# A change to a kernel

A Trainium2 kernel in raw Bass. Each change is traced through the code before it is run; then its result is given, and at the end why.

## The inputs

From the reference program:

~~~python
D_MODEL = 2048
BATCH = 1
SEQ = 256
DEPTH = 1
GRID_W = 64
CTX_LEN = 256
EPS = 1e-6
N_MOD = 6
D_MIX = D_MODEL
D_FOURIER = D_MIX // 2
N_FOURIER_GROUPS = 4
FOURIER_GROUP = D_FOURIER // N_FOURIER_GROUPS
D_SSM = D_MIX - D_FOURIER
SSM_HEAD_DIM = 64
SSM_HEADS = D_SSM // SSM_HEAD_DIM
SSM_GROUPS = 2
SSM_STATE = 128
SSM_CONV = 3
SSM_CHUNK = 128
D_BC = SSM_GROUPS * SSM_STATE
D_XBC = D_SSM + 2 * D_BC
OFF_Z = D_FOURIER
OFF_XBC = OFF_Z + D_SSM
OFF_DT = OFF_XBC + D_XBC
D_IN_PROJ = OFF_DT + 2 * SSM_HEADS
PEER_HEADS = 8
PEER_TOPK = 16
PEER_N_KEYS = 128
PEER_EXPERTS = PEER_N_KEYS * PEER_N_KEYS
PEER_KEY_DIM = 128
PEER_HALF = PEER_KEY_DIM // 2
PEER_TOKEN_BLOCK = 128
kernel_name = 'fourier_ssd_peer_hybrid_dit'
~~~

The reference program's inputs, by name, type and shape:

~~~text
x: float32 [1, 256, 2048]
c: float32 [1, 2048]
ctx: float32 [1, 256, 2048]
c_ctx: float32 [2048]
w_mod: float32 [1, 2048, 12288]
b_mod: float32 [1, 12288]
g_pre_mix: float32 [1, 2048]
g_post_mix: float32 [1, 2048]
g_pre_ffn: float32 [1, 2048]
g_post_ffn: float32 [1, 2048]
w_in: float32 [1, 2048, 3616]
w_fmix: float32 [1, 4, 256, 256]
conv_w: float32 [1, 3, 1536]
conv_b: float32 [1, 1536]
dt_bias_f: float32 [1, 16]
dt_bias_b: float32 [1, 16]
a_log_f: float32 [1, 16]
a_log_b: float32 [1, 16]
d_skip_f: float32 [1, 16]
d_skip_b: float32 [1, 16]
ssm_norm_w: float32 [1, 1024]
w_out: float32 [1, 2048, 2048]
w_query: float32 [1, 2048, 1024]
sub_keys_1: float32 [1, 8, 128, 64]
sub_keys_2: float32 [1, 8, 128, 64]
expert_u: float32 [1, 16384, 2048]
expert_v: float32 [1, 16384, 2048]
~~~

## The kernel

This version passes the check below. Parts that the changes do not touch are left out, as marked.

~~~python
from contextlib import ExitStack
import concourse.bass as bass
from concourse import mybir
F32 = mybir.dt.float32
U32 = mybir.dt.uint32
ALU = mybir.AluOpType
ACT = mybir.ActivationFunctionType
AX = mybir.AxisListType
P = 128
D = 2048
KT = D // P
NQ = 512
EPS = 1e-6
HEADS, HD = 16, 64
OFF_XBC, OFF_DT = 2048, 3584
XBLK, BBLK, NBLK = 8, 10, 12
GROUPS = 4
NF = 129
PH = 8
TOPK = 16
NKEYS = 128
UNITS = 2 * PH
GR = 4
# ... lines 24 to 51 stand in the diff
C_C, C_CTX, C_BMOD, C_GPM, C_GQM, C_GPF, C_GQF, C_CW, C_CB, C_NW = 0, 16, 32, 128, 144, 160, 176, 192, 228, 240
NCOL = 248
K_ID, K_ONE, K_TU, K_TL, K_MF, K_MB = range(6)
NCST = 6
KIB = 256
RING = ([("in", OFF_XBC + n * NQ) for n in range(3)]
        + [("in", n * NQ) for n in range(4)]
# ... lines 59 to 66 left out
PIECES = 4
# ... lines 68 to 70 left out
LATE = 5
# ... lines 72 to 78 left out
KEYS_AFTER, PAIRS_AFTER = 1, 5
FIRST_KEYS_AFTER, FIRST_PAIRS_AFTER, FIRST_WEIGHTS_AFTER = 4, 9, 3
WEIGHTS_AFTER = 15
STATES = [(2, 0), (3, 0), (3, 1), (2, 1), (0, 0), (1, 1)]
# ... lines 83 to 89 stand in the diff
        arena = ctx.enter_context(nc.sbuf_tensor("arena", [P, 207 * KIB], F32))
        PS = ctx.enter_context(nc.psum_tensor("PS", [P, 8, NQ], F32))
        def sem(name):
            return ctx.enter_context(nc.semaphore(name))
        def at(kib, words):
            assert int(kib * KIB) + words <= 207 * KIB
            return arena[:, int(kib * KIB):int(kib * KIB) + words]
# ... lines 97 to 121 left out
        BT = at(156, 1024).rearrange("p (g t) -> p g t", g=2)
# ... lines 123 to 128 left out
        Grow = [at(96, D), at(104, D), at(170, D), at(80, D)]
        h2T = [at(80 + 8 * t, D).rearrange("p (k t) -> p k t", k=KT) for t in range(2)]
        keys = at(152, 2048).rearrange("p (h n) -> p h n", h=PH)
        qT = at(162, 2048).rearrange("p (h t) -> p h t", h=PH)
        scores = [at(k, 2048).rearrange("p (u n) -> p u n", u=PH) for k in (96, 170)]
# ... lines 134 to 154 stand in the diff
        modrow = [temp[:, 512 * i:512 * i + 512] for i in range(2)]
        s2pad = temp[:, 1032:1544].rearrange("p (k c) -> p k c", c=32)
        convin = [temp[:, 516 * i:516 * i + 516].rearrange("p (s t) -> p s t", s=2) for i in range(2)]
# ... lines 158 to 161 left out
        GT = temp[:, 3080:3592].rearrange("p (g c l) -> p g c l", g=2, c=2)
        rowsT, cumT = temp[:, 3840:3968], temp[:, 3968:4096]
# ... lines 164 to 172 stand in the diff
            used[0] += n
# ... lines 174 to 179 stand in the diff
        tailc, rowv = tails[:, 0:64].rearrange("p (v k) -> p v k", v=4), tails[:, 64:192]
        ssq, rstd = small(4), small(4)
        gsq, grs = small(4), small(4)
        ysq, yss = small(8), small(2)
        xsq, fsq, fss = small(2), small(8), small(2)
# ... lines 185 to 189 left out
        iota16, sel32 = fixed[:, 0:16], fixed[:, 16:48]
        iota128 = small(P)
# ... lines 192 to 196 left out
        v12 = exv[:, 0:32].rearrange("p (a k) -> p a k", a=2)
        i12 = exu[:, 32:64].rearrange("p (a k) -> p a k", a=2)
        i12f = exv[:, 64:96].rearrange("p (a k) -> p a k", a=2)
        pos = exu[:, 112:128]
        posh = exu[:, 128:160].rearrange("p (a k) -> p a k", a=2)
        ident, ones = cst[:, K_ID, :], cst[:, K_ONE, :]
# ... lines 203 to 241 left out
        dram_out, grow_in = sem("dram_out"), sem("grow_in")
        x1_ready, h2_ready = [sem(n) for n in (
            "x1_ready", "h2_ready")]
        h2T_ps, h2T_evac, q_ps, q_evac, keys_zero, sc_ps, sc_evac = [sem(n) for n in (
            "h2T_ps", "h2T_evac", "q_ps", "q_evac", "keys_zero", "sc_ps", "sc_evac")]
        u_in = [sem(f"u_in{s}") for s in range(NU)]
        v_in = [sem(f"v_in{s}") for s in range(V_SLOTS)]
        blk_done = sem("blk_done")
        right_added = sem("right_added")
        tile_in = [sem(f"tile_in{s}") for s in range(TILES)]
        slots_ps, slots_evac, oh1_ready, oh2_dve, oh2_ready = [sem(n) for n in (
            "slots_ps", "slots_evac", "oh1_ready", "oh2_dve", "oh2_ready")]
        g_ps, g_evac, tile_used, row_added = [sem(n) for n in (
            "g_ps", "g_evac", "tile_used", "row_added")]
        early_in = [sem(f"early_in{s}") for s in range(EARLY)]
        nmax_ready, eexp_ready, idx_ready, gate_ready = sem("nmax_ready"), sem("eexp_ready"), sem("idx_ready"), sem("gate_ready")
        u_used, v_used, coef_ready = sem("u_used"), sem("v_used"), sem("coef_ready")
        gelu_ready, coef_done, route_step = [sem(n) for n in (
            "gelu_ready", "coef_done", "route_step")]
        tailc_ready, dtpart_ready = sem("tailc_ready"), sem("dtpart_ready")
        fsq_ready, out_ready, out_done = [sem(n) for n in (
            "fsq_ready", "out_ready", "out_done")]
# ... lines 264 to 266 left out
            def step(ins):
                count[0] += 1
                ins.then_inc(order, 1)
                eng.wait_ge(order, count[0])
# ... lines 271 to 273 left out
        def _(sp):
# ... lines 275 to 323 left out
            def decay_load(i):
                c, d = divmod(i, 2)
                r0 = 64 * d + HEADS * c
                src = cum_dram[r0:r0 + HEADS, :].rearrange("h l -> (h l)").unsqueeze(0).to_broadcast([P, HEADS * P])
# ... lines 328 to 332 left out
            def grow_load(v):
                src = rows_dram[KT * v:KT * v + KT, :].rearrange("k p -> (k p)").unsqueeze(0).to_broadcast([P, D])
                sp.dma_start(Grow[v], src).then_inc(grow_in, 16)
# ... lines 336 to 368 left out
            sp.dma_start(keys[0:64, :, 0:NKEYS], k1t).then_inc(keys_in, 16)
            sp.dma_start(keys[64:P, :, NKEYS:2 * NKEYS], k2t).then_inc(keys_in, 16)
            for j in range(R_QUERY, len(RING)):
                ring_load(j)
            for t in range(2):
                sp.wait_ge(x1_ready, t + 1)
# ... lines 375 to 385 stand in the diff
                src = expert_v.rearrange("(a b) n -> a b n", b=NKEYS)[:, i, HALF:D]
# ... lines 387 to 397 stand in the diff
                sp.wait_ge(out_ready, i + 1)
                sp.dma_start(out[t * P:(t + 1) * P, part], x1row[t][:, part]).then_inc(out_done, 16)
            sp.wait_ge(out_done, 2 * PARTS * 16)
        @block.gpsimd
        def _(pool):
# ... lines 403 to 407 left out
            def tail_load(s, half, k, slots=tail_slot):
                src = w_mod[k * P:(k + 1) * P, half * 1024 + 4096:half * 1024 + 5120]
                nc.gpsimd.dma_start(slots[s], src).then_inc(tail_in[s], 16)
# ... lines 411 to 471 left out
            def gather_u(n):
                if n % TOPK == 0:
                    pool.wait_ge(idx_ready, n // TOPK + 1)
                if n < U_EARLY:
                    if n == EARLY - 1:
                        pool.wait_ge(h2_ready, 2)
                    if n >= EARLY:
                        pool.wait_ge(u_used, n - EARLY + 1)
                    gather(expert_u, early[n % EARLY], early_in[n % EARLY], n)
                    return
                if n == U_EARLY:
                    pool.wait_ge(q_ps, UNITS)
                if n >= U_EARLY + NU:
                    pool.wait_ge(u_used, n - NU + 1)
                s = (n - U_EARLY) % NU
                gather(expert_u, uslot[s], u_in[s], n)
            def gather_v(m):
                if m == 0:
                    pool.wait_ge(dram_out, 80)
                if m >= V_SLOTS:
                    pool.wait_ge(v_used, m - V_SLOTS + 1)
# ... lines 493 to 514 stand in the diff
                    gather(expert_u if kind == "u" else expert_v, slot, arrived, i)
            pool.wait_ge(col_ps, 8)
            for n in range(N_DENSE):
                gather_u(n)
                for m in V_AT[n]:
# ... lines 520 to 523 left out
        def _(act):
            step = chain(act, act_order)
            A = nc.scalar.activation
            act.wait_ge(small_in, 16 * N_SMALL)
            A(s2[:, :, 0], cols[:, C_C:C_C + KT], ACT.Silu).then_inc(s2_ready, 1)
            A(s2[:, :, 1], cols[:, C_CTX:C_CTX + KT], ACT.Silu).then_inc(s2_ready, 1)
# ... lines 530 to 673 left out
            def wo_out(n, t):
                act.wait_ge(wo_ps, OUT_ORDER.index((n, t)) + 1)
                ps = PS[:, (n % 2) * 2 + t, :]
                dst = yrow[t][:, n * NQ:(n + 1) * NQ]
# ... lines 678 to 707 left out
            def softmax_exp(u):
                p = u % 2
                act.wait_ge(nmax_ready, u + 1)
                A(eexp[p], tops[p], ACT.Exp, bias=nmax[:, p:p + 1], accum_out=esum[:, p:p + 1]).then_inc(eexp_ready, 1)
            h2T_out(0)
            for u in range(UNITS):
                t, h = divmod(u, PH)
                act.wait_ge(q_ps, u + 1)
                A(qT[:, h, t * P:(t + 1) * P], PS[:, 4 + u % 2, 0:P], ACT.Copy).then_inc(q_evac, 1)
# ... lines 717 to 721 left out
                    h2T_out(1)
                if u == EXP_AT:
# ... lines 724 to 757 stand in the diff
                A(diag_slot[m % DIAGS], ident, ACT.Copy, scale=coef[:, m:m + 1]).then_inc(coef_ready, 1)
            def unit(u):
                p = u % BUF
                for g in range(TOPK // GR):
                    act.wait_ge(u_used, u * TOPK + GR * (g + 1))
                    if g == 0:
                        act.wait_ge(gate_ready, u + 1)
                    A(gelu[:, p, GR * g:GR * g + GR], dots[:, p, GR * g:GR * g + GR], ACT.Gelu).then_inc(gelu_ready, 1)
                    act.wait_ge(gelu_ready, u * (TOPK // GR) + g + 1)
                    for j in range(GR * g, GR * g + GR):
# ... lines 768 to 797 stand in the diff
                A(squares[b], src, ACT.Square, accum_out=fsq[:, col:col + 1]).then_inc(fsq_ready, 1)
# ... lines 799 to 817 stand in the diff
            step = chain(dve, dve_order)
            V = nc.vector
            tt, stt, ts = V.tensor_tensor, V.scalar_tensor_tensor, V.tensor_scalar
            step(V.memset(s2pad, 0.0))
            step(V.memset(tails[:, 2 * KT:4 * KT], 0.0))
            dve.wait_ge(s2_ready, 2)
            V.tensor_copy(s2pad[:, :, 0:2], s2).then_inc(s2pad_ready, 1)
            def normalise(t):
                r = rstd[:, t:t + 1]
                dve.wait_ge(ssq_ready, t + 1)
                ts(r, ssq[:, t:t + 1], 1.0 / D, EPS, ALU.mult, ALU.add).then_inc(var_ready, 1)
# ... lines 829 to 847 left out
            def mod_columns(c):
                ks = slice(4 * (c % 4), 4 * (c % 4) + 4)
# ... lines 850 to 855 left out
            for c in range(4):
                mod_columns(c)
                ks = slice(4 * c, 4 * c + 4)
# ... lines 859 to 866 left out
            def tail_tiles(n0, n1):
                for n in range(n0, n1):
                    half, k = divmod(n, KT)
                    slot = n % (MORE_TAILS if half < 4 else TAILS)
                    times = n // MORE_TAILS + 1 if half < 4 else 4 * KT // MORE_TAILS + (n - 4 * KT) // TAILS + 1
                    if half >= 6:
                        slot = (n - 6 * KT) % LATE
# ... lines 874 to 1031 left out
            def yt_out(c):
                dve.wait_ge(yt_ps, c + 1)
                nw = cols[:, C_NW:C_NW + 8].unsqueeze(2).to_broadcast([P, 8, P])
                src = PS[:, 6 - 4 * c:8 - 4 * c, :].rearrange("p b (k t) -> p (b k) t", t=P)
# ... lines 1036 to 1061 left out
            def h2_make(t):
# ... lines 1063 to 1065 left out
                dve.wait_ge(grow_in, 48)
                step(stt(h2row[t], xrow[t], q, Grow[2], ALU.mult, ALU.mult))
                dve.wait_ge(grow_in, 32)
                tt(h2row[t], h2row[t], Grow[1], ALU.add).then_inc(h2_ready, 1)
# ... lines 1070 to 1073 left out
            go = chain(dve, route_step)
            def top16(vals, inds, src, cut):
                go(V.max(vals[:, 0:8], src))
                go(V.max_index(inds[:, 0:8], vals[:, 0:8], src))
                go(V.match_replace(cut, vals[:, 0:8], src, LOWEST))
                go(V.max(vals[:, 8:16], cut))
# ... lines 1080 to 1088 stand in the diff
                      v12[:, 1, :].unsqueeze(1).to_broadcast([P, TOPK, TOPK]), ALU.add))
            def pick_pairs(u):
                p, top = u % 2, tops[u % 2]
                top16(top, pos, cand, cand_cut)
# ... lines 1093 to 1104 stand in the diff
                    ts(idx_left[:, at_u], idx[:, at_u], 1, None, ALU.logical_shift_left).then_inc(idx_ready, 1)
                else:
                    stt(idx[:, at_u], e1, float(NKEYS), e2, ALU.mult, ALU.add).then_inc(idx_ready, 1)
            def weights(u):
                p = u % 2
                dve.wait_ge(eexp_ready, u + 1)
                go(V.reciprocal(esum[:, p:p + 1], esum[:, p:p + 1]))
                ts(gate[:, u % BUF, :], eexp[p], esum[:, p:p + 1], None, ALU.mult).then_inc(gate_ready, 1)
                dve.wait_ge(gate_ready, u + 1)
            def dot(n):
                u, j = divmod(n, TOPK)
                if n < U_EARLY:
                    rows = early[n % EARLY]
# ... lines 1118 to 1125 stand in the diff
                    dve.wait_ge(u_in[s], 16 * ((n - U_EARLY) // NU + 1))
# ... lines 1127 to 1154 stand in the diff
                a, c = acc, coef[:, m:m + 1]
                if m == BLK:
                    dve.wait_ge(g_ps, 2 * BATCHES)
                    ins = ts(a[:, 0:HALF], row, c, None, ALU.mult)
                elif m < N_DENSE:
                    ins = stt(a[:, 0:HALF], row, c, a[:, 0:HALF], ALU.mult, ALU.add)
# ... lines 1161 to 1178 stand in the diff
                    add_row(i, row[:, 0:HALF])
# ... lines 1180 to 1195 stand in the diff
                    part = slice(q * D // PARTS, (q + 1) * D // PARTS)
                    stt(x1row[blk][:, part], grown[blk][:, part], f, x1row[blk][:, part], ALU.mult, ALU.add).then_inc(out_ready, 1)
            pick_keys(0)
            x1_variance(1)
            pick_pairs(0)
            h2_make(1)
            for n in range(N_DENSE):
                dot(n)
                if n in weights_after:
                    weights(weights_after[n])
                if n in keys_after:
# ... lines 1207 to 1237 stand in the diff
            M = nc.tensor.matmul
            def ring_wait(j):
# ... lines 1240 to 1280 left out
            def xbc(b):
# ... lines 1282 to 1288 left out
                dst = PS[:, xbc_bank(b), 0:256 * ns]
# ... lines 1290 to 1552 left out
            def key_scores(u):
                t, h = divmod(u, PH)
                pe.wait_ge(q_evac, u + 1)
                if u >= 2:
                    pe.wait_ge(sc_evac, u - 1)
                if u == 0:
                    pe.wait_ge(rows_evac, 2)
                M(PS[:, 6 + u % 2, 0:256], qT[:, h, t * P:(t + 1) * P], keys[:, h, :], start=True, stop=True).then_inc(sc_ps, 1)
            h2_transposes(0)
            for u in range(UNITS):
# ... lines 1563 to 1565 left out
                if u != 1:
                    key_scores(max(u - 1, 0))
# ... lines 1568 to 1621 stand in the diff
                all_experts(i, 0)
                all_experts(i, 1).then_inc(tile_used, 1)
            for blk in range(2):
                for i in range(NKEYS - LAST_TILES, NKEYS):
                    pe.wait_ge(tile_in[i % TILES], 16 * (i // TILES + 1))
                    all_experts(i, blk)
# ... lines 1628 to 1630 left out
def _layout(i):
# ... lines 1632 to 1642 left out
    cols = np.concatenate([_columns(i["c"]), _columns(i["c_ctx"]), _columns(i["b_mod"]), _columns(i["g_pre_mix"]),
                           _columns(i["g_post_mix"]), _columns(i["g_pre_ffn"]), _columns(i["g_post_ffn"]),
                           conv_w, _columns(i["conv_b"]), _columns(i["ssm_norm_w"])], axis=1)
    rows = np.concatenate([np.asarray(i[k]).reshape(-1) for k in ("dt_bias_f", "dt_bias_b", "a_log_f", "a_log_b",
# ... lines 1647 to 1666 left out
~~~

## The check

Each version is built for the chip and then run in the instruction-level simulator with its race detector on. The run must end, and the outputs must be finite and agree with the reference within bounds. A version can fail by a data race, a semaphore race, a deadlock, NaN or inf, wrong values, a read of memory that it has not written, or a refusal by the build. The simulator fills memory that was never written with NaN and refuses most reads of bytes that still belong to an earlier tile.

## Change 1, to the kernel above

~~~diff
--- before.py
+++ after.py
@@ -24,28 +24,35 @@
 NU = 8
 EARLY = 5
 U_EARLY = 20
-BUF = 4
+BUF = 6
 PARTS = 4
 HALF = D // 2
 BLK = PH * TOPK
-DENSE = UNITS - 2
+DENSE = UNITS - 4
 N_DENSE = DENSE * TOPK
-SLOTS = [BLK, N_DENSE - BLK]
+LEFT = N_DENSE - BLK
 BATCH = 4
 BATCHES = P // BATCH
+STACKED = BATCHES // 2
 V_SLOTS = 4
 TILES = 4
 LAST_TILES = 4
-DIAGS = 5
-V_AT = {n: [m for m in range(BLK) if 20 + 203 * m // BLK == n] for n in range(N_DENSE)}
-H_AT, G_AT = [{n + 2 * b: b for b in range(BATCHES)} for n in (146, 150)]
-T_AT, T_MORE = 140, 216
-ITEMS = [x for i in range(2 * TOPK) for x in (("u", N_DENSE + i), ("pair", BLK + 2 * i))]
-ITEMS += [x for i in range(TOPK) for x in (("full", N_DENSE + 2 * i), ("full", N_DENSE + 2 * i + 1), ("pair", BLK + 4 * TOPK + 2 * i))]
-ACT_BATCHES = [b for b in range(BATCHES, 2 * BATCHES) if b % 4 == 3]
-N_RING = 4
-ROWS = [m for kind, i in ITEMS for m in {"u": [], "pair": [i, i + 1], "full": [i]}[kind]]
-GAIN_AT, CLOSE_AT = 100, 107
+DIAGS = 6
+V_EARLY = 112
+V_POS = [20 + 110 * m // 62 if m < 62 else 130 + 57 * (m - 62) // 50 for m in range(V_EARLY)]
+V_AT = {n: [m for m in range(V_EARLY) if V_POS[m] == n] for n in range(N_DENSE + 16)}
+OH2_AT, OH1_AT, OUT_AT, G_AT = [{n + 7 * b // 4: b for b in range(BATCHES)} for n in (130, 133, 135, 143)]
+T_AT, T_ACT, DUP_AT, T_MORE, T_MORE_ACT = 134, 130, 178, 188, 187
+ROUTE_AT = {16 + 49 * (r - 2) // 4: r for r in range(2, UNITS)}
+ITEMS = [x for i in range(8) for x in (("u", N_DENSE + 2 * i), ("u", N_DENSE + 2 * i + 1), ("pe", V_EARLY + 2 * i))]
+ITEMS += [("u", N_DENSE + 16 + i) for i in range(4)]
+ITEMS += [x for i in range(LEFT // 2) for x in (("pair", BLK + 2 * i), ("u", N_DENSE + 20 + i))]
+ITEMS += [("u", N_DENSE + 20 + LEFT // 2 + i) for i in range(44 - LEFT // 2)]
+ITEMS += [("full", N_DENSE + i) for i in range(4 * TOPK)]
+WIDE_ITEMS = 20
+RING_OF = [k % 5 if k < WIDE_ITEMS else (k - WIDE_ITEMS) % 4 for k in range(len(ITEMS))]
+ROWS = [m for kind, i in ITEMS for m in {"u": [], "pe": [], "pair": [i, i + 1], "full": [i]}[kind]]
+GAIN_AT, CLOSE_AT, RIGHT_AT = 132, len(ITEMS) - 16, len(ITEMS) - 8
 TAILS, MORE_TAILS = 4, 8
 MASKED = -1e30
 LOWEST = -3.0e38
@@ -83,7 +90,8 @@
 def xbc_bank(b):
     return b if b < AHEAD else 6 if b == AHEAD else b % 2
 def ring_count(k):
-    return 16 * U_EARLY // EARLY + sum(32 if kind == "pair" else 16 for kind, _ in ITEMS[k % N_RING:k + 1:N_RING])
+    mine = [j for j in range(k + 1) if RING_OF[j] == RING_OF[k]]
+    return 16 * U_EARLY // EARLY + sum(32 if ITEMS[j][0] in ("pe", "pair") else 16 for j in mine)
 def build(nc, x, ctx_in, w_mod, w_in, w_fmix, w_out, w_query, k1t, k2t, expert_u, expert_v,
           cols_in, rows_in, cst_in, dft_in, iota_in, out):
     with ExitStack() as ctx:
@@ -134,21 +142,22 @@
         uslot = [at(8 * s, D) for s in range(NU)]
         early = [at(k, D) for k in (112, 120, 128, 191, 104)]
         vslot = [at(64 + 4 * s, HALF) for s in range(V_SLOTS)]
-        bring = [at(k, D) for k in (152, 64, 72, 199)]
-        tile = [at(k, HALF) for k in (191, 195, 172, 178)]
+        bring = [at(k, D) for k in (152, 64, 72, 199, 170)]
+        tile = [at(k, HALF) for k in (172, 191, 195, 178)]
         acc = at(160, D)
         G = [at(k, P * P).rearrange("p (i t) -> p i t", i=P) for k in (80, 0)]
-        oh1, oh2 = [[at(k, BATCH * P).rearrange("p (t i) -> p t i", t=BATCH) for k in ks] for ks in ((160, 162), (164, 166, 168, 170))]
+        oh1, oh2 = [[at(k, BATCH * P).rearrange("p (t i) -> p t i", t=BATCH) for k in ks] for ks in ((191, 193, 195, 197), (160, 162, 164, 166, 168))]
         eT, coefT = at(180.5, 2 * P).rearrange("p (a t) -> p a t", a=2), at(181.5, P)
-        e_all = [at(k, 2 * BLK) for k in (204.5, 205.5)]
+        e_all = at(204.5, 4 * BLK).rearrange("p (a n) -> p a n", a=2)
+        e_twice = at(170, 4 * LEFT).rearrange("p (a s n) -> p a s n", a=2, s=2)
         coef, idx = at(185, 2 * BLK), at(186, 2 * BLK).bitcast(U32)
-        idx_left = at(182.75, N_DENSE).bitcast(U32)
+        idx_left = at(183.125, N_DENSE).bitcast(U32)
         x1row = [at(88 + 8 * t, D) for t in range(2)]
         squares = [at(104 + 4 * b, HALF) for b in range(4)]
         grown = [at(120 + 8 * b, D) for b in range(2)]
         x1_dram = nc.dram_tensor("x1_rows", (2 * P, D), F32, kind="Internal").ap()
         dft = at(178, 1536).rearrange("p (b m n) -> p b m n", b=2, m=3)
-        diag_slot = [at(178 + 0.5 * s, P) for s in range(DIAGS)]
+        diag_slot = [at(k, P) for k in (178, 178.5, 179, 179.5, 180, 187)]
         cst = at(184, NCST * P).rearrange("p (m n) -> p m n", m=NCST)
         misc = at(187.5, 896)
         temp = at(191, 16 * KIB)
@@ -164,9 +173,9 @@
         rows_dram = nc.dram_tensor("tail_rows", (64, P), F32, kind="Internal").ap()
         cum_dram = nc.dram_tensor("cum_rows", (P, P), F32, kind="Internal").ap()
         ex = at(199, 7 * KIB)
-        s_cur, s_cut = ex[:, 0:256], ex[:, 256:384]
-        onehot = ex[:, 384:640].rearrange("p (a b) -> p a b", a=TOPK)
-        cand, cand_cut = ex[:, 640:896], ex[:, 896:1152]
+        s_cut = ex[:, 0:128]
+        onehot = ex[:, 640:1152].rearrange("p (v a b) -> p v a b", v=2, a=TOPK)
+        cand, cand_cut = ex[:, 128:384], ex[:, 384:640]
         used = [0]
         def small(n, space=misc, dtype=F32):
             a = used[0]
@@ -174,6 +183,7 @@
             assert used[0] <= 896
             return space.bitcast(dtype)[:, a:a + n] if dtype != F32 else space[:, a:a + n]
         cols = small(NCOL)
+        coef_twice = cols[:, 0:2 * LEFT].rearrange("p (s n) -> p s n", s=2)
         s2 = small(2 * KT).rearrange("p (k c) -> p k c", c=2)
         modc, scl, shf = [small(2 * KT).rearrange("p (k s) -> p k s", s=2) for _ in range(3)]
         tails = small(64 + 128)
@@ -375,11 +385,12 @@
                 sp.dma_start(x1_dram[t * P:(t + 1) * P, :], xrow[t]).then_inc(dram_out, 16)
             def tile_load(i):
                 if i == 0:
-                    sp.wait_ge(u_used, U_EARLY)
+                    sp.wait_ge(u_used, ITEMS[WIDE_ITEMS - 1][1] + 1)
+                elif i == 1:
+                    sp.wait_ge(g_ps, 2 * BATCHES - 4)
                 elif i == 2:
-                    sp.wait_ge(idx_ready, UNITS)
+                    sp.wait_ge(g_ps, 2 * BATCHES)
                 elif i == 3:
-                    sp.wait_ge(g_ps, 2 * BATCHES)
                     sp.wait_ge(v_used, BLK)
                 elif i >= TILES:
                     sp.wait_ge(tile_used, i - TILES + 1)
@@ -387,11 +398,6 @@
                 sp.dma_start(tile[i % TILES], src).then_inc(tile_in[i % TILES], 16)
             for i in range(NKEYS):
                 tile_load(i)
-                if i == NKEYS // 2:
-                    grow_load(3)
-                    sp.wait_ge(dram_out, 80)
-                    for t in range(2):
-                        sp.dma_start(x1row[t], x1_dram[t * P:(t + 1) * P, :]).then_inc(grow_in, 16)
             for i in range(2 * PARTS):
                 t, q = divmod(i, PARTS)
                 part = slice(q * D // PARTS, (q + 1) * D // PARTS)
@@ -493,22 +499,26 @@
                 gather(expert_half, vslot[m % V_SLOTS], v_in[m % V_SLOTS], m, idx_left)
             def item_load(k):
                 kind, i = ITEMS[k]
-                slot, arrived = bring[k % N_RING], early_in[k % N_RING]
+                slot, arrived = bring[RING_OF[k]], early_in[RING_OF[k]]
+                before = [j for j in range(k) if RING_OF[j] == RING_OF[k]]
                 if k == 0:
                     pool.wait_ge(sc_ps, UNITS)
                 elif k in (1, 2):
-                    pool.wait_ge(v_used, BLK)
+                    pool.wait_ge(v_used, V_EARLY)
                 elif k == 3:
                     pool.wait_ge(idx_ready, UNITS)
-                if k >= N_RING:
-                    before, j = ITEMS[k - N_RING]
-                    if before == "u":
+                    pool.wait_ge(slots_ps, 3)
+                if before:
+                    what, j = ITEMS[before[-1]]
+                    if what == "u":
                         pool.wait_ge(u_used, j + 1)
+                    elif what == "pe":
+                        pool.wait_ge(v_used, j + 2)
                     else:
-                        pool.wait_ge(row_added, ROWS.index(j + 1 if before == "pair" else j) + 1)
+                        pool.wait_ge(row_added, ROWS.index(j + 1 if what == "pair" else j) + 1)
                 if kind == "u" and i % TOPK == 0:
                     pool.wait_ge(idx_ready, i // TOPK + 1)
-                if kind == "pair":
+                if kind in ("pe", "pair"):
                     gather(expert_half, slot[:, 0:HALF], arrived, i, idx_left)
                     gather(expert_half, slot[:, HALF:D], arrived, i + 1, idx_left)
                 else:
@@ -724,34 +734,56 @@
                     softmax_exp(0)
             scores_out(UNITS - 1)
             softmax_exp(1)
-            def slots_out(blk):
-                act.wait_ge(slots_ps, 2 * blk + 1)
-                if blk:
-                    act.wait_ge(oh1_ready, BATCHES)
-                used = slice(0, SLOTS[blk])
-                A(eT[used, 0, :], PS[used, 2, 0:P], ACT.Copy)
-                A(eT[used, 1, :], PS[used, 2, P:2 * P], ACT.Copy).then_inc(slots_evac, 1)
-            def coef_out(blk):
-                act.wait_ge(slots_ps, 2 * blk + 2)
-                A(coefT[0:SLOTS[blk], :], PS[0:SLOTS[blk], 3, 0:P], ACT.Copy).then_inc(slots_evac, 1)
+            def slots_out():
+                act.wait_ge(slots_ps, 1)
+                A(eT[:, 0, :], PS[:, 2, 0:P], ACT.Copy)
+                A(eT[:, 1, :], PS[:, 2, P:2 * P], ACT.Copy).then_inc(slots_evac, 1)
+            def coef_out():
+                act.wait_ge(slots_ps, 2)
+                A(coefT, PS[:, 3, 0:P], ACT.Copy).then_inc(slots_evac, 1)
+            def indices_twice():
+                act.wait_ge(idx_ready, DENSE)
+                for a in range(2):
+                    ins = A(e_twice[:, a], e_all[:, a, BLK:N_DENSE].unsqueeze(1).to_broadcast([P, 2, LEFT]), ACT.Copy)
+                ins.then_inc(slots_evac, 1)
+            def stacked(dst, src):
+                A(dst[0:LEFT, 0:P // 2], src[0:LEFT, 0:P // 2], ACT.Copy)
+                return A(dst[LEFT:P, 0:P // 2], src[LEFT:P, P // 2:P], ACT.Copy)
+            def slots_out_stacked():
+                act.wait_ge(slots_ps, 3)
+                act.wait_ge(oh1_ready, BATCHES)
+                stacked(eT[:, 0, :], PS[:, 2, 0:P])
+                stacked(eT[:, 1, :], PS[:, 2, P:2 * P]).then_inc(slots_evac, 1)
+            def coef_twice_out():
+                A(coef_twice, coef[:, BLK:N_DENSE].unsqueeze(1).to_broadcast([P, 2, LEFT]), ACT.Copy).then_inc(slots_evac, 1)
+            def coef_out_stacked():
+                act.wait_ge(slots_ps, 4)
+                stacked(coefT, PS[:, 3, 0:P]).then_inc(slots_evac, 1)
             def second_halves(b):
-                blk, t = divmod(b * BATCH, P)
-                used = slice(0, SLOTS[blk])
-                act.wait_ge(slots_evac, 2 * blk + 2)
-                if b >= 4:
-                    act.wait_ge(g_ps, b - 3)
-                o = oh2[b % 4][used]
+                act.wait_ge(slots_evac, 2)
+                if b >= 5:
+                    act.wait_ge(g_ps, b - 4)
+                o, t = oh2[b % 5], b * BATCH
                 for i in range(BATCH):
-                    ins = A(o[:, i, :], iota128[used], ACT.Abs, scale=-1.0, bias=eT[used, 1, t + i:t + i + 1])
+                    ins = A(o[:, i, :], iota128, ACT.Abs, scale=-1.0, bias=eT[:, 1, t + i:t + i + 1])
                 step(ins)
                 step(A(o, o, ACT.Relu, scale=-1.0, bias=1.0))
                 for i in range(BATCH):
-                    ins = A(o[:, i, :], o[:, i, :], ACT.Copy, scale=coefT[used, t + i:t + i + 1])
+                    ins = A(o[:, i, :], o[:, i, :], ACT.Copy, scale=coefT[:, t + i:t + i + 1])
                 ins.then_inc(oh2_ready, 1)
-            def g_out(b):
-                blk, t = divmod(b * BATCH, P)
-                act.wait_ge(g_ps, b + 1)
-                A(G[blk][:, :, t:t + BATCH], PS[:, 6 + b % 2, :].rearrange("p (t i) -> p i t", t=BATCH), ACT.Copy).then_inc(g_evac, 1)
+            def first_halves_stacked(b):
+                act.wait_ge(slots_evac, 4)
+                act.wait_ge(g_ps, BATCHES - 3 + b if b < 4 else BATCHES + 2 * (b - 3))
+                o, t = oh1[b % 4], b * BATCH
+                for i in range(BATCH):
+                    ins = A(o[:, i, :], iota128, ACT.Abs, scale=-1.0, bias=eT[:, 0, t + i:t + i + 1])
+                step(ins)
+                A(o, o, ACT.Relu, scale=-1.0, bias=1.0).then_inc(oh1_ready, 1)
+            def g_out(q):
+                blk, b = divmod(q, BATCHES)
+                t = (b % 2) * (P // 2) + (b // 2) * BATCH if blk else b * BATCH
+                act.wait_ge(g_ps, q + 1)
+                A(G[blk][:, :, t:t + BATCH], PS[:, 6 + q % 2, :].rearrange("p (t i) -> p i t", t=BATCH), ACT.Copy).then_inc(g_evac, 1)
             def diagonal(m):
                 if m >= DIAGS:
                     act.wait_ge(v_used, m - DIAGS + 1)
@@ -768,30 +800,43 @@
                         n = u * TOPK + j
                         A(coef[:, n:n + 1], gelu[:, p, j:j + 1], ACT.Copy, scale=gate[:, p, j:j + 1]).then_inc(coef_done, 1)
                     act.wait_ge(coef_done, u * TOPK + GR * (g + 1))
-                    if g == 0 and 1 <= u < UNITS - 1:
-                        softmax_exp(u + 1)
                     first = u * TOPK + GR * g
-                    for n in range(first, first + GR):
-                        for m in V_AT.get(n + 6, []):
+                    group = range(first, first + GR)
+                    if N_DENSE - 1 in group:
+                        coef_twice_out()
+                    for n in group:
+                        if n - 5 in ROUTE_AT:
+                            softmax_exp(ROUTE_AT[n - 5])
+                        if n in OUT_AT:
+                            g_out(OUT_AT[n])
+                    for n in group:
+                        for m in V_AT.get(n + 10, []):
                             diagonal(m)
-                    for n in range(first, first + GR):
-                        if n == T_AT:
-                            slots_out(0)
-                            coef_out(0)
-                        if n == T_MORE:
-                            slots_out(1)
-                        if n in G_AT:
-                            g_out(G_AT[n])
-                        if n in H_AT:
-                            second_halves(H_AT[n])
+                    for n in group:
+                        if n == T_ACT:
+                            slots_out()
+                            coef_out()
+                        if n == DUP_AT:
+                            indices_twice()
+                        if n in OH2_AT:
+                            second_halves(OH2_AT[n])
+                        if n == T_MORE_ACT:
+                            slots_out_stacked()
             for u in range(DENSE):
                 unit(u)
-            coef_out(1)
-            second_halves(ACT_BATCHES[0])
-            for b in range(BATCHES, 2 * BATCHES):
-                g_out(b)
-                if b + 3 in ACT_BATCHES[1:]:
-                    second_halves(b + 3)
+            first_halves_stacked(0)
+            coef_out_stacked()
+            for b in range(1, 3):
+                first_halves_stacked(b)
+            for m in range(V_EARLY, V_EARLY + 2):
+                diagonal(m)
+            for b in range(STACKED):
+                g_out(BATCHES + 2 * b)
+                g_out(BATCHES + 2 * b + 1)
+                if b + 3 < STACKED:
+                    first_halves_stacked(b + 3)
+                if V_EARLY + 2 + b < BLK:
+                    diagonal(V_EARLY + 2 + b)
             for u in range(DENSE, UNITS):
                 unit(u)
             def square(b, src, col):
@@ -799,19 +844,20 @@
             def last_root(blk):
                 act.wait_ge(var_ready, ROOT_F + blk + 1)
                 A(fss[:, blk:blk + 1], fss[:, blk:blk + 1], ACT.Sqrt).then_inc(std_ready, 1)
+            act.wait_ge(tile_used, NKEYS // 2)
+            act.wait_ge(dram_out, 80)
+            nc.scalar.dma_start(Grow[3], rows_dram[KT * 3:KT * 4, :].rearrange("k p -> (k p)").unsqueeze(0).to_broadcast([P, D])).then_inc(grow_in, 16)
+            for t in range(2):
+                nc.scalar.dma_start(x1row[t], x1_dram[t * P:(t + 1) * P, :]).then_inc(grow_in, 16)
             act.wait_ge(v_used, BLK)
-            act.wait_ge(tile_used, NKEYS // 2)
             square(0, PS[:, 0:2, :].rearrange("p b n -> p (b n)"), 0)
             A(warm, ident[:, 0:1], ACT.Sqrt)
             act.wait_ge(blk_done, 1)
             square(2, PS[:, 2:4, :].rearrange("p b n -> p (b n)"), 1)
             last_root(0)
-            act.wait_ge(row_added, len(ROWS))
-            square(1, acc[:, 0:HALF], 4)
             for h in range(2):
-                act.wait_ge(right_added, h + 1)
-                part = slice(HALF + h * NQ, HALF + (h + 1) * NQ)
-                A(squares[3][:, h * NQ:(h + 1) * NQ], acc[:, part], ACT.Square, accum_out=fsq[:, 5 + h:6 + h]).then_inc(fsq_ready, 1)
+                act.wait_ge(row_added, len(ROWS) + h)
+                square(1 + 2 * h, acc[:, h * HALF:(h + 1) * HALF], 4 + h)
             last_root(1)
         @block.vector
         def _(dve):
@@ -1080,9 +1126,8 @@
                 go(V.max_index(inds[:, 8:16], vals[:, 8:16], cut))
             def pick_keys(u):
                 dve.wait_ge(sc_evac, u + 1 if u <= 1 else UNITS)
-                go(V.tensor_copy(s_cur, scores[u // PH][:, u % PH, :]))
                 for a in range(2):
-                    top16(v12[:, a, :], i12[:, a, :], s_cur[:, a * NKEYS:(a + 1) * NKEYS], s_cut)
+                    top16(v12[:, a, :], i12[:, a, :], scores[u // PH][:, u % PH, a * NKEYS:(a + 1) * NKEYS], s_cut)
                 go(V.tensor_copy(i12f, i12))
                 c3 = cand.rearrange("p (a b) -> p a b", a=TOPK)
                 go(tt(c3, v12[:, 0, :].unsqueeze(2).to_broadcast([P, TOPK, TOPK]),
@@ -1093,12 +1138,11 @@
                 ts(nmax[:, p:p + 1], top[:, 0:1], -1.0, None, ALU.mult).then_inc(nmax_ready, 1)
                 go(ts(posh[:, 0, :], pos, 4, None, ALU.logical_shift_right))
                 go(ts(posh[:, 1, :], pos, TOPK - 1, None, ALU.bitwise_and))
-                for a in range(2):
-                    go(tt(onehot, posh[:, a, :].unsqueeze(2).to_broadcast([P, TOPK, TOPK]),
-                          iota16.unsqueeze(1).to_broadcast([P, TOPK, TOPK]), ALU.is_equal))
-                    go(tt(onehot, onehot, i12f[:, a, :].unsqueeze(1).to_broadcast([P, TOPK, TOPK]), ALU.mult))
-                    go(V.tensor_reduce(e_all[a][:, u * TOPK:(u + 1) * TOPK], onehot, AX.X, ALU.add))
-                e1, e2 = [e[:, u * TOPK:(u + 1) * TOPK] for e in e_all]
+                go(tt(onehot, posh.unsqueeze(3).to_broadcast([P, 2, TOPK, TOPK]),
+                      iota16.unsqueeze(1).unsqueeze(1).to_broadcast([P, 2, TOPK, TOPK]), ALU.is_equal))
+                go(tt(onehot, onehot, i12f.unsqueeze(2).to_broadcast([P, 2, TOPK, TOPK]), ALU.mult))
+                go(V.tensor_reduce(e_all[:, :, u * TOPK:(u + 1) * TOPK], onehot, AX.X, ALU.add))
+                e1, e2 = [e_all[:, a, u * TOPK:(u + 1) * TOPK] for a in range(2)]
                 at_u = slice(u * TOPK, (u + 1) * TOPK)
                 if u < DENSE:
                     go(stt(idx[:, at_u], e1, float(NKEYS), e2, ALU.mult, ALU.add))
@@ -1118,8 +1162,8 @@
                     dve.wait_ge(early_in[n % EARLY], 16 * (n // EARLY + 1))
                 elif n >= N_DENSE:
                     k = ITEMS.index(("u", n))
-                    rows = bring[k % N_RING]
-                    dve.wait_ge(early_in[k % N_RING], ring_count(k))
+                    rows = bring[RING_OF[k]]
+                    dve.wait_ge(early_in[RING_OF[k]], ring_count(k))
                 else:
                     s = (n - U_EARLY) % NU
                     rows = uslot[s]
@@ -1127,28 +1171,23 @@
                 V.tensor_tensor_reduce(out=rows, in0=rows, in1=h2row[u // PH], scale=1.0,
                                        scalar=0.0, op0=ALU.mult, op1=ALU.add,
                                        accum_out=dots[:, u % BUF, j:j + 1]).then_inc(u_used, 1)
-            keys_after = {FIRST_KEYS_AFTER: 1} | {TOPK * (r - 1) + KEYS_AFTER: r for r in range(2, UNITS)}
-            pairs_after = {FIRST_PAIRS_AFTER: 1} | {TOPK * (r - 1) + PAIRS_AFTER: r for r in range(2, UNITS)}
-            weights_after = {FIRST_WEIGHTS_AFTER: 0} | {TOPK * (r - 1) + WEIGHTS_AFTER: r for r in range(1, UNITS)}
-            def one_hot(dst, a, b):
-                blk, t = divmod(b * BATCH, P)
-                n = SLOTS[blk]
-                return tt(dst[b % len(dst)][0:n], iota128[0:n].unsqueeze(1).to_broadcast([n, BATCH, P]),
-                          eT[0:n, a, t:t + BATCH].unsqueeze(2).to_broadcast([n, BATCH, P]), ALU.is_equal)
+            keys_after = {FIRST_KEYS_AFTER: 1} | {n + 1: r for n, r in ROUTE_AT.items()}
+            pairs_after = {FIRST_PAIRS_AFTER: 1} | {n + 5: r for n, r in ROUTE_AT.items()}
+            weights_after = {FIRST_WEIGHTS_AFTER: 0, WEIGHTS_AFTER: 1} | {n + 13: r for n, r in ROUTE_AT.items()}
             def first_halves(b):
-                dve.wait_ge(slots_evac, 1 if b < BATCHES else 3)
+                dve.wait_ge(slots_evac, 1)
+                if b >= 4:
+                    dve.wait_ge(g_ps, b - 3)
+                t = b * BATCH
+                tt(oh1[b % 4], iota128.unsqueeze(1).to_broadcast([P, BATCH, P]),
+                   eT[:, 0, t:t + BATCH].unsqueeze(2).to_broadcast([P, BATCH, P]), ALU.is_equal).then_inc(oh1_ready, 1)
+            def second_halves_stacked(b):
                 if b == 0:
-                    dve.wait_ge(sc_ps, UNITS)
-                if b >= 2:
-                    dve.wait_ge(g_ps, b - 1)
-                one_hot(oh1, 0, b).then_inc(oh1_ready, 1)
-            def second_halves(b):
-                t = b * BATCH - P
-                used = slice(0, SLOTS[1])
-                if b == BATCHES:
-                    dve.wait_ge(slots_evac, 4)
+                    dve.wait_ge(slots_evac, 6)
+                dve.wait_ge(g_ps, BATCHES + (2 * (b - 4) if b >= 5 else 0))
+                t = b * BATCH
                 for i in range(BATCH):
-                    ins = ts(oh2[b % 4][used, i, :], iota128[used], eT[used, 1, t + i:t + i + 1], coefT[used, t + i:t + i + 1],
+                    ins = ts(oh2[b % 5][:, i, :], iota128, eT[:, 1, t + i:t + i + 1], coefT[:, t + i:t + i + 1],
                              ALU.is_equal, ALU.mult)
                 ins.then_inc(oh2_dve, 1)
             def add_row(m, row):
@@ -1161,18 +1200,23 @@
                 elif m == N_DENSE:
                     ts(a[:, HALF:D], row[:, HALF:D], c, None, ALU.mult)
                     ins = stt(a[:, 0:HALF], row[:, 0:HALF], c, a[:, 0:HALF], ALU.mult, ALU.add)
+                elif m == ROWS[-1]:
+                    stt(a[:, 0:HALF], row[:, 0:HALF], c, a[:, 0:HALF], ALU.mult, ALU.add).then_inc(row_added, 1)
+                    ins = stt(a[:, HALF:D], row[:, HALF:D], c, a[:, HALF:D], ALU.mult, ALU.add)
                 else:
                     ins = stt(a, row, c, a, ALU.mult, ALU.add)
                 ins.then_inc(row_added, 1)
-                dve.wait_ge(row_added, ROWS.index(m) + 1)
+                dve.wait_ge(row_added, len(ROWS) + 1 if m == ROWS[-1] else ROWS.index(m) + 1)
             def item(k):
                 kind, i = ITEMS[k]
                 if kind == "u":
                     dot(i)
                     return
-                row = bring[k % N_RING]
+                if kind == "pe":
+                    return
+                row = bring[RING_OF[k]]
                 dve.wait_ge(coef_done, i + 2 if kind == "pair" else i + 1)
-                dve.wait_ge(early_in[k % N_RING], ring_count(k))
+                dve.wait_ge(early_in[RING_OF[k]], ring_count(k))
                 if kind == "full":
                     add_row(i, row)
                 else:
@@ -1180,16 +1224,13 @@
                     add_row(i + 1, row[:, HALF:D])
             def close(blk):
                 f = fss[:, blk:blk + 1]
-                dve.wait_ge(fsq_ready, {0: 2, 1: 5}[blk])
-                n = {0: 2, 1: 3}[blk]
-                step(V.tensor_reduce(f, fsq[:, 4 * blk:4 * blk + n], AX.X, ALU.add))
+                if blk:
+                    tt(grown[1][:, 0:HALF], acc[:, 0:HALF], Grow[3][:, 0:HALF], ALU.mult)
+                dve.wait_ge(fsq_ready, 2 * blk + 2)
+                step(V.tensor_reduce(f, fsq[:, 4 * blk:4 * blk + 2], AX.X, ALU.add))
                 ts(f, f, 1.0 / D, EPS, ALU.mult, ALU.add).then_inc(var_ready, 1)
-                if blk:
-                    for h in range(2):
-                        part = slice(HALF + h * NQ, HALF + (h + 1) * NQ)
-                        tt(grown[1][:, part], acc[:, part], Grow[3][:, part], ALU.mult)
-                else:
-                    tt(grown[0][:, HALF:D], PS[:, 2:4, :].rearrange("p b n -> p (b n)"), Grow[3][:, HALF:D], ALU.mult)
+                right = acc[:, HALF:D] if blk else PS[:, 2:4, :].rearrange("p b n -> p (b n)")
+                tt(grown[blk][:, HALF:D], right, Grow[3][:, HALF:D], ALU.mult)
                 dve.wait_ge(std_ready, ROOT_F + blk + 1)
                 step(V.reciprocal(f, f))
                 for q in range(PARTS):
@@ -1207,31 +1248,25 @@
                     pick_keys(keys_after[n])
                 if n in pairs_after:
                     pick_pairs(pairs_after[n])
-                if n in G_AT:
-                    first_halves(G_AT[n])
-            for b in range(BATCHES, 2 * BATCHES):
-                first_halves(b)
-                if b not in ACT_BATCHES:
-                    second_halves(b)
-            pick_keys(UNITS - 1)
-            pick_pairs(UNITS - 1)
+                if n in OH1_AT:
+                    first_halves(OH1_AT[n])
             for k in range(len(ITEMS)):
                 item(k)
-                if ITEMS[k] == ("u", N_DENSE + TOPK - 1):
-                    weights(UNITS - 1)
-                if k == CLOSE_AT:
-                    close(0)
+                kind, n = ITEMS[k]
+                if kind == "u" and 0 <= n - N_DENSE - 1 < STACKED:
+                    second_halves_stacked(n - N_DENSE - 1)
                 if k == GAIN_AT:
                     dve.wait_ge(fsq_ready, 1)
                     dve.wait_ge(grow_in, 96)
                     dve.wait_ge(tile_used, 100)
                     tt(grown[0][:, 0:HALF], PS[:, 0:2, :].rearrange("p b n -> p (b n)"), Grow[3][:, 0:HALF], ALU.mult)
-            for h in range(2):
-                part = slice(HALF + h * NQ, HALF + (h + 1) * NQ)
-                dve.wait_ge(blk_done, 2 + h)
-                tt(acc[:, part], acc[:, part], PS[:, 4 + h, :], ALU.add).then_inc(right_added, 1)
-            dve.wait_ge(right_added, 2)
-            tt(grown[1][:, 0:HALF], acc[:, 0:HALF], Grow[3][:, 0:HALF], ALU.mult)
+                if k == CLOSE_AT:
+                    close(0)
+                if k == RIGHT_AT:
+                    dve.wait_ge(blk_done, 2)
+                    right = acc[:, HALF:D].rearrange("p (b n) -> p b n", b=2)
+                    tt(right, right, PS[:, 4:6, :], ALU.add).then_inc(right_added, 1)
+                    dve.wait_ge(right_added, 1)
             close(1)
         @block.tensor
         def _(pe):
@@ -1568,54 +1603,73 @@
                 if u == H2T_AT:
                     h2_transposes(1)
             key_scores(UNITS - 1)
-            def expert_rows(m):
-                pe.wait_ge(v_in[m % V_SLOTS], 16 * (m // V_SLOTS + 1))
+            def expert_rows(m, slot):
                 pe.wait_ge(coef_ready, m + 1)
                 for b in range(2):
-                    ins = M(PS[:, b, :], diag_slot[m % DIAGS], vslot[m % V_SLOTS][:, b * NQ:(b + 1) * NQ], start=(m == 0), stop=(m == BLK - 1))
+                    ins = M(PS[:, b, :], diag_slot[m % DIAGS], slot[:, b * NQ:(b + 1) * NQ], start=(m == 0), stop=(m == BLK - 1))
                 ins.then_inc(v_used, 1)
-            def slot_transposes(blk):
-                pe.wait_ge(idx_ready, (PH, DENSE)[blk])
-                if blk:
-                    pe.wait_ge(slots_evac, 2)
-                part = slice(blk * BLK, blk * BLK + SLOTS[blk])
-                nc.tensor.transpose(PS[0:SLOTS[blk], 2, 0:P], e_all[0][:, part], ident)
-                nc.tensor.transpose(PS[0:SLOTS[blk], 2, P:2 * P], e_all[1][:, part], ident).then_inc(slots_ps, 1)
-            def coef_transpose(blk):
-                pe.wait_ge(coef_done, blk * BLK + SLOTS[blk])
-                nc.tensor.transpose(PS[0:SLOTS[blk], 3, 0:P], coef[:, blk * BLK:blk * BLK + SLOTS[blk]], ident).then_inc(slots_ps, 1)
+            def early_rows(m):
+                pe.wait_ge(v_in[m % V_SLOTS], 16 * (m // V_SLOTS + 1))
+                expert_rows(m, vslot[m % V_SLOTS])
+            def row_pair(m):
+                k = ITEMS.index(("pe", m))
+                pe.wait_ge(early_in[RING_OF[k]], ring_count(k))
+                for h in range(2):
+                    expert_rows(m + h, bring[RING_OF[k]][:, h * HALF:(h + 1) * HALF])
+            def slot_transposes():
+                pe.wait_ge(idx_ready, PH)
+                nc.tensor.transpose(PS[:, 2, 0:P], e_all[:, 0, 0:BLK], ident)
+                nc.tensor.transpose(PS[:, 2, P:2 * P], e_all[:, 1, 0:BLK], ident).then_inc(slots_ps, 1)
+            def coef_transpose():
+                pe.wait_ge(coef_done, BLK)
+                nc.tensor.transpose(PS[:, 3, 0:P], coef[:, 0:BLK], ident).then_inc(slots_ps, 1)
+            def slot_transposes_stacked():
+                pe.wait_ge(slots_evac, 3)
+                for a in range(2):
+                    ins = nc.tensor.transpose(PS[:, 2, a * P:(a + 1) * P], e_twice[:, a].rearrange("p s n -> p (s n)"), ident)
+                ins.then_inc(slots_ps, 1)
+            def coef_transpose_stacked():
+                pe.wait_ge(slots_evac, 5)
+                nc.tensor.transpose(PS[:, 3, 0:P], coef_twice.rearrange("p s n -> p (s n)"), ident).then_inc(slots_ps, 1)
+            def bank_free(q):
+                pe.wait_ge(g_evac, q - 1) if q >= 2 else pe.wait_ge(sc_evac, UNITS)
             def scatter(b):
                 pe.wait_ge(oh1_ready, b + 1)
-                if b < BATCHES:
-                    pe.wait_ge(oh2_ready, b + 1)
-                elif b in ACT_BATCHES:
-                    pe.wait_ge(oh2_ready, BATCHES + ACT_BATCHES.index(b) + 1)
-                else:
-                    pe.wait_ge(oh2_dve, b - BATCHES + 1 - len([a for a in ACT_BATCHES if a < b]))
-                pe.wait_ge(g_evac, b - 1) if b >= 2 else pe.wait_ge(sc_evac, UNITS)
-                used = slice(0, SLOTS[b // BATCHES])
+                pe.wait_ge(oh2_ready, b + 1)
+                bank_free(b)
                 for i in range(BATCH):
-                    ins = M(PS[:, 6 + b % 2, i * P:(i + 1) * P], oh1[b % 2][used, i, :], oh2[b % 4][used, i, :], start=True, stop=True)
+                    ins = M(PS[:, 6 + b % 2, i * P:(i + 1) * P], oh1[b % 4][:, i, :], oh2[b % 5][:, i, :], start=True, stop=True)
                 ins.then_inc(g_ps, 1)
+            def scatter_stacked(b):
+                pe.wait_ge(oh1_ready, BATCHES + b + 1)
+                pe.wait_ge(oh2_dve, b + 1)
+                for h in range(2):
+                    bank_free(BATCHES + 2 * b + h)
+                    part = slice(h * LEFT, (h + 1) * LEFT)
+                    for i in range(BATCH):
+                        ins = M(PS[:, 6 + h, i * P:(i + 1) * P], oh1[b % 4][part, i, :], oh2[b % 5][part, i, :], start=True, stop=True)
+                    ins.then_inc(g_ps, 1)
             def all_experts(i, blk):
                 for h in range(2):
                     ins = M(PS[:, 2 + 2 * blk + h, :], G[blk][:, i, :], tile[i % TILES][:, h * NQ:(h + 1) * NQ], start=(i == 0), stop=(i == NKEYS - 1))
-                    if i == NKEYS - 1 and blk + h:
-                        ins.then_inc(blk_done, 1)
+                if i == NKEYS - 1:
+                    ins.then_inc(blk_done, 1)
                 return ins
-            for n in range(N_DENSE):
+            for n in range(N_DENSE + 16):
                 if n == T_AT:
-                    slot_transposes(0)
-                    coef_transpose(0)
+                    slot_transposes()
+                    coef_transpose()
                 if n == T_MORE:
-                    slot_transposes(1)
+                    slot_transposes_stacked()
                 for m in V_AT[n]:
-                    expert_rows(m)
+                    early_rows(m)
                 if n in G_AT:
                     scatter(G_AT[n])
-            coef_transpose(1)
-            for b in range(BATCHES):
-                scatter(BATCHES + b)
+            coef_transpose_stacked()
+            for b in range(STACKED):
+                scatter_stacked(b)
+                if b % 2:
+                    row_pair(V_EARLY + b - 1)
             pe.wait_ge(g_evac, 2 * BATCHES)
             for i in range(NKEYS - LAST_TILES):
                 pe.wait_ge(tile_in[i % TILES], 16 * (i // TILES + 1))
~~~

### Trace

1. Hunks in order.
- Constants: BUF 6, DENSE 12, so N_DENSE 192 and LEFT 64. STACKED is 16, DIAGS 6, V_EARLY 112. New schedules are V_POS, OH2_AT, OH1_AT, OUT_AT, G_AT, ROUTE_AT, ITEMS and RING_OF.
- `ring_count`: counts per RING_OF slot.
- Layout: `bring` gains 170, `tile` is permuted, `oh1` moves to 191..198, `oh2` gets five slots at 160..169. `e_all` is merged, `e_twice` is at 170, `idx_left` at 183.125, a sixth diag slot at 187.
- `ex`: `s_cur` dropped, `onehot` doubled. `coef_twice` lies over `cols`.
- SP: new tile_load waits; the late loads move to ACT.
- Pool: item_load gets "pe" items and new waits.
- ACT: slots_out, stacked copies, first_halves_stacked, g_out and the unit order; the tail squares.
- DVE: top16 straight from scores, merged one-hot, routing times, stacked second halves, add_row, close.
- PE: early_rows, row_pair, stacked transposes and scatter, blk_done on all four last matmuls.

2. Space. `oh2` covers 160..170 KiB and `scores[1]` covers 170..178, so they are disjoint. `e_twice` is 256 words, 170..171, which is the unit 8 row of `scores[1]`. `indices_twice` waits `idx_ready` 12, which follows `pick_keys(8)` on DVE, and `pick_keys(12..15)` read 174..178. `idx_left` is 192 words, 183.125..183.875, below `cst` at 184. `diag_slot` at 187..187.5 sits between `idx` (ends at 187) and `misc` (187.5). Who else used 187 is in lines left out.

3. Tile slots. `tile[0]` (172..176) lies in `bring[4]`. Items 4, 9, 14, 19 use that ring slot, and ITEMS[19] is ("u", 205). SP waits `u_used` 206, after the last of them. `tile[1]` (191..195) covers `oh1[0]` and `oh1[1]`, last used by stacked batches 12 and 13. After batch 13 `g_ps` is 32 + 28 = 60, the value waited for. `tile[2]` waits 64. `tile[3]` (178..182) covers diagonals, `eT` and `coefT`, and waits `v_used` 128 as well. These close.

4. Item ring. k=3 (199..207) overwrites `e_all`, and it waits `idx_ready` 16 and `slots_ps` 3. k=7 reuses slot 2 after pe 112 and waits `v_used` 114. That needs `row_pair(112)` after `scatter_stacked(1)`, which needs `oh2_dve` 2, set after dot 194 (k=3, already loaded). No cycle there. `acc` starts at item 28 behind `g_ps` 64, and the last `second_halves_stacked(15)` follows dot 208, item 24. This closes too.

5. Coefficient lookahead on ACT. `diagonal(m)` is issued for `V_AT.get(n + 10)`. First trip: V_POS[0] = 20, so ACT n=10, in group 8..11. `coef[0]` was written in the first group. Last: V_POS[111] = 130 + 57*49//50 = 185, ACT n=175, and 111 < 175. Every early coefficient exists before its diagonal.

6. First-block transposes. PE at n=134 needs early rows with V_POS up to 133, whose diagonals are issued by ACT n=123. ACT's `slots_out` at n=130 stands in group 128..131, after that group's diagonals (V_POS up to 141). `coef_transpose` needs `coef_done` 128, already reached. No cycle. `second_halves(0)` at n=130 also runs here, and DVE's `first_halves(0)` after dot 133 needs only `slots_evac` 1.

7. The first scatter and its evacuation. OUT_AT[135] = 0 and G_AT[143] = 0. With GR = 4, unit 8 has groups 128..131, 132..135, and so on, so n=135 is the last member of group 132..135. In that group the ACT code runs first `if n in OUT_AT: g_out(OUT_AT[n])` for all n in the group, and only in a second loop `for m in V_AT.get(n + 10, []): diagonal(m)`. Question: does PE reach `scatter(0)` without the diagonals of this same group?

8. V_POS near there:
- m=72: 130 + 570//50 = 141.
- m=73: 130 + 627//50 = 142.
- m=74: 130 + 684//50 = 143.
Before group 132..135, ACT has issued diagonals for n up to 131, so V_POS up to 141, so m = 0..72. That is 73 increments of `coef_ready`.

9. PE's loop takes `for m in V_AT[n]: early_rows(m)` before `if n in G_AT: scatter(G_AT[n])`. At n=142 it runs `early_rows(73)`, whose `expert_rows` does `pe.wait_ge(coef_ready, m + 1)`, a wait for 74. Only `diagonal` increments `coef_ready` in the printed lines. PE stands at n=142 and has not reached `scatter(0)` at n=143.

10. ACT in group 132..135 runs `g_out(0)`: `act.wait_ge(g_ps, q + 1)`, a wait for 1. `g_ps` is incremented by `scatter` and `scatter_stacked` only, and `scatter(0)` is its first increment. ACT's `diagonal(73)` is later in the same ACT stream. So ACT waits for PE's scatter and PE waits for ACT's diagonal. Can the engine pass the wait? The Trainium skill's PSUM page describes the ScalarE queue as strict FIFO, and its TensorE page allows only LDWEIGHTS to be pulled ahead, with matmuls in program order. Neither frees the cycle: the semaphore increments belong to instructions behind the waits.

11. Is the intended offset different from this reading? PE index 143 matches ACT index 133 through the lookahead of 10, so g_out at 135 would be late enough if each n were handled alone. The grouping by four moves `g_out` ahead of all four diagonals of its group. The removed code ran the diagonal loop first and `g_out` after it, with G_AT indices shared by PE and ACT, so it did not close this loop. A middle case, b=4: OUT_AT key 142, group 140..143. Diagonals so far reach V_POS 149, while scatter(4) is at PE n=150. V_POS[79] is 130 + 969//50 = 149 and V_POS[80] is 130 + 1026//50 = 150, so `early_rows(80)` would block the same way.

12. Effects on others. DVE continues to n=140, where OH1_AT[140] = 4 waits `g_ps` 1, and stops. Pool stops once the v slots and then the u slots are full. SP waits for `u_used` 206. Nothing remaining can increment `g_ps` or `coef_ready`.

13. Remaining places. `coef_twice` overwrites `cols` (128 of 248 words) late, near n=191; most readers of `cols` are in lines left out. `onehot` with `e_all[:, :, ...]` has matching shapes [P,2,16,16] to [P,2,16]. `add_row` on the last row increments `row_added` twice and waits 129, in agreement with ACT's `len(ROWS) + h`. `blk_done`: block 0's two matmuls each increment at the end of i=127; ACT's wait for 1 could pass after the first, with the second on bank 3 still open. That is a possible fault, but it lies far after the stop in step 10.

14. Weighing: the cycle between `g_out(0)` and `early_rows(73)` is independent of timing and is met at about two thirds of the dense part. The `blk_done` question comes only in the tail and is not reached. The forecast is a deadlock.

Verdict before the run: it deadlocks (chance of passing: 4 in 100).

### Result

The version deadlocked.

~~~text
DeadlockException: Deadlock detected!
simulate(): machine quiescent with 28 timeline(s) still parked — deadlock:
  core 0 I-1671: parked on SemWait { wait: SyncWait { sync_type: semaphore, id: 246, ant_name: Some("v_used"), wait_mode: sem_ge_imm, wait_value: Some(74), wait_reg: None }, receive_overhead_ns: 8 }
  core 0 I-203: parked on SemWait { wait: SyncWait { sync_type: semaphore, id: 245, ant_name: Some("u_used"), wait_mode: sem_ge_imm, wait_value: Some(206), wait_reg: None }, receive_overhead_ns: 0 }
  core 0 I-3633: parked on SemWait { wait: SyncWait { sync_type: semaphore, id: 232, ant_name: Some("g_ps"), wait_mode: sem_ge_imm, wait_value: Some(1), wait_reg: None }, receive_overhead_ns: 8 }
[cut]
~~~

## Trying a fix

Steps 9 and 10 found it: `g_ps` 1 is the wait of `g_out(0)` or of DVE's `first_halves(4)`; `v_used` 74 is Pool's `gather_v(77)`, held by `early_rows(73)`; `u_used` 206 is `tile_load(0)`. Each group's diagonals must precede its `g_out`, which also covers step 11's b=4.

~~~diff
--- before.py
+++ after.py
@@ -808,10 +808,10 @@
                         if n - 5 in ROUTE_AT:
                             softmax_exp(ROUTE_AT[n - 5])
-                        if n in OUT_AT:
-                            g_out(OUT_AT[n])
                     for n in group:
                         for m in V_AT.get(n + 10, []):
                             diagonal(m)
                     for n in group:
+                        if n in OUT_AT:
+                            g_out(OUT_AT[n])
                         if n == T_ACT:
                             slots_out()
~~~

`g_out(b)` at ACT index n waits for PE index n + 8, and the group's diagonals now reach at least V_POS n + 10. Those diagonals need PE only about four indices past the group, where scatters use evacuations from earlier groups. The last group and the stacked batches count through as well. The remaining risk is a race the deadlock hid, such as readers of `cols` or of the space at 187 in left-out lines; it weighs moderately. Chance of passing: 70 in 100.

The patched version passed the check.

The pass confirms that issuing each group's diagonals before its `g_out` removes the stop, and the patched version was not run on a chip. It cures the fault and adds no wait. It gives up evacuating a G bank before the same group's diagonals. "must precede" is too strong: a later `OUT_AT` base such as 137 also gives coverage to 145, beyond 143, by arithmetic, though not run. The feared races in left-out lines did not show in the check.

## Why change 1 failed

The rule is in the code: a semaphore increment issued behind a wait in one engine's stream cannot help to satisfy that wait. The strict FIFO that the Trainium skill's PSUM page gives for ScalarE agrees. Before the change each group's diagonals were issued ahead of its `g_out`. A chip would hang too.

The trace in hindsight. Steps 7 to 10 decided it.

Step 13 is false: "block 0's two matmuls each increment". `if i == NKEYS - 1` stands after the `for h` loop, so each block increments `blk_done` once, after its second half: 2 in all. The suspected early pass of ACT's wait for 1 does not exist, in the patched version either. Step 1's "blk_done on all four last matmuls" is the same error.

Step 12 is false in "once the v slots and then the u slots are full": Pool stops at `gather_v(77)`. Its `gather_u(147)` waited only for `u_used` 140, and DVE reaches 141.

Other users of 187 (step 2) and the readers of `cols` (step 13) rest on left-out lines; the patched version keeps both placements and passes.

To carry over. When work is interleaved by index tables but issued in groups of several indices, check the group's internal order: every increment of the waiting engine that the partner engine needs before the awaited one must be issued ahead of the wait. Where the wait stands ahead of its own group's increments, count only to the previous group's end.
